# A change to a kernel

A Trainium2 kernel in raw Bass. Each change is traced through the code before it is run; then its result is given, and at the end why.

## The inputs

From the reference program:

~~~python
D_MODEL = 1024
BATCH = 1
SEQ = 256
DEPTH = 2
HEAD_DIM = 64
ROPE_DIM = HEAD_DIM // 4
ROPE_THETA = 500000.0
N_FOX_HEADS = 8
N_DSA_HEADS = 8
N_MOBA_HEADS = D_MODEL // HEAD_DIM
DSA_KV_RANK = 128
DSA_NOPE_DIM = HEAD_DIM - ROPE_DIM
DSA_V_DIM = HEAD_DIM
N_IDX_HEADS = 4
IDX_DIM = 64
DSA_TOPK_MAX = 256
MOBA_BLOCK = 256
MOBA_TOPB_MAX = 3
D_FF = 2816
CONV_WIDTH = 3
Q_BLOCK = 128
MOBA_Q_CHUNK = 16
EPS = 1e-6
N_EVEN = (DEPTH + 1) // 2
N_ODD = DEPTH // 2
FOX_WIDTH = N_FOX_HEADS * HEAD_DIM
DSA_WIDTH = N_DSA_HEADS * HEAD_DIM
EVEN_SIZES = (FOX_WIDTH, FOX_WIDTH, FOX_WIDTH, N_FOX_HEADS, DSA_WIDTH, DSA_KV_RANK, ROPE_DIM,
              N_IDX_HEADS * IDX_DIM, IDX_DIM, N_IDX_HEADS)
EVEN_IN_DIM = sum(EVEN_SIZES)
ODD_IN_DIM = 3 * N_MOBA_HEADS * HEAD_DIM
DEPTH_2 = 1
CHUNK = 64
QBLK = 128
P_DIM = 256
MLA_HEADS = 8
Q_LORA = 256
KV_LORA = 128
NOPE_D = 64
ROPE_D = 32
V_D = 64
ROPE_THETA_2 = 10000.0
ML_HEADS = 4
ML_HD = 128
ML_W = ML_HEADS * ML_HD
CONV_K = 4
def setup_inputs(seed=0):
    out = dict(first_inputs(seed))
    for name, value in second_inputs(seed + 1).items():
        if name != "x":
            out[name + "_2"] = value
    return out
def setup_inputs(seed=0):
    import zlib
    import numpy as np
    out = dict(_drawn_inputs(seed))
    spreads = {}
    factors = {'g_ckv': 4.686,
     'conv_b': 3.63,
     'q_norm_g_2': 3.416,
     'kv_norm_g_2': 2.883,
     'b_igate_2': 200.0,
     'b_router_group_2': 38.053,
     'b_router_expert_2': 15.023,
     'norm_ple_g_2': 68.219,
     'conv_b_2': 4.767,
     'mh_norm_g_2': 3.902,
     'ml_skip_2': 6.017,
     'norm_ffn_g_2': 3.465}
    for name, (base, spread) in spreads.items():
        noise = np.random.default_rng([zlib.crc32(name.encode()), seed]).standard_normal(out[name].shape)
        drawn = base * np.exp(spread * noise) if base else spread * noise
        out[name] = __import__('jax').numpy.asarray(drawn.astype(out[name].dtype))
    for name, factor in factors.items():
        out[name] = (out[name] * factor).astype(out[name].dtype)
    return out
~~~

## The kernel

This version passes the check below. Parts that the changes do not touch are left out, as marked.

~~~python
from contextlib import ExitStack
from itertools import chain, product
import numpy as np
import concourse.bass as bass
from concourse import mybir
ALU = mybir.AluOpType
ACT = mybir.ActivationFunctionType
F32 = mybir.dt.float32
F32R = mybir.dt.float32r
I32 = mybir.dt.int32
AX = mybir.AxisListType.X
P = 128
S = 256
DM = 1024
NEG = -1.0e30
LOW = -3.0e38
EPS = 1e-6
C_ID, C_U, C_ONE = 0, 128, 256
# ... lines 19 to 22 left out
C_W = 1278
# ... lines 24 to 48 left out
        self.sem, self.n = sem, 0
    def inc(self, ins):
        self.n += 1
        ins.then_inc(self.sem, 1)
        return self.n
# ... lines 54 to 59 left out
    def wait_ge(self, sem, value):
        if self.seen.get(sem.name, 0) < value:
            self.seen[sem.name] = value
            self.e.wait_ge(sem, value)
class Count:
    def __init__(self, sem):
        self.sem, self.n, self.at = sem, 0, {}
    def inc(self, ins, *name):
        self.n += 1
        self.at[name] = self.n
        ins.then_inc(self.sem, 1)
def build(nc, A, out):
    with ExitStack() as ctx:
        def sb(name, shape, dt=F32):
            return ctx.enter_context(nc.sbuf_tensor(name, shape, dt))
        def sem(name):
            return ctx.enter_context(nc.semaphore(name))
        bank = [ctx.enter_context(nc.psum_tensor(f"ps{i}", [P, 512], F32)) for i in range(8)]
        full = [sem(f"full{i}") for i in range(8)]
        drained = [sem(f"drained{i}") for i in range(8)]
# ... lines 80 to 82 left out
        xs = sb("xs", [P, 2, DM])
        mix = xs
        cst = sb("cst", [P, C_W])
# ... lines 86 to 99 left out
        st = sb("st", [P, 64])
        rin = sb("rin", [P, 16])
# ... lines 102 to 117 left out
        def opened(*shapes):
            room = ExitStack()
            stages[0] += 1
            return [room] + [room.enter_context(nc.sbuf_tensor(f"{n}_{stages[0]}", sh, dt)) for n, sh, dt in shapes]
# ... lines 122 to 159 left out
        r1, ScT, S_, xg, smr, ringx, ysh, ysl, xh, xl, w10, wt10 = opened(
            ("ScT", [P, 4, S], F32R), ("S_", [P, 2, 2, S], F32R), ("xg", [P, 2, 8, S], F32), ("smb", [P, 3, 384], F32),
            ("ringx", [P, NX, UW], F32), ("ysh", [P, DM], F32R), ("ysl", [P, DM], F32R), ("xh", [P, 2, DM], F32R),
            ("xl", [P, 2, DM], F32R), ("w10", [P, 2, 10, 10], F32R), ("wt10", [P, 2, 2, 10], F32))
        hT = xg[:, 1, :, :]
        r1.close()
        r1, _, gfl, gw2, _, gw3, hhp, hlp, sg, gw0 = opened(
            ("gap0", [P, DM], F32), ("gfl", [P, DM], F32), ("gw2", [P, 2, 1024], F32R), ("gap1", [P, 2048 + 1152], F32),
            ("gw3", [P, 10, 1024], F32R), *HH, ("sg", [P, 2, 1024], F32), ("gw0", [P, 4, 1024], F32R))
        r1.close()
        gate_w = [(gw0[:, 2 * c], gw0[:, 2 * c + 1]) for c in range(2)] + [(gw2[:, 0], gw2[:, 1])]
        gate_w += [(gw3[:, 2 * c], gw3[:, 2 * c + 1]) for c in range(5)]
        ple = gfin
        slot = [ring[:, i, :] for i in range(NU)] + [ringx[:, i, :] for i in range(NX)] + [xs[:, :, :].rearrange("p t d -> p (t d)")]
        XS = NU + NX
        units, chunks = [], []
        def unit(name, *parts):
            units.append((name, parts))
            return len(units) - 1
        def cols_of(W, n0, width):
            return [unit(None, (lambda v: v[:, 0:4 * width].rearrange("p (k n) -> p k n", k=4),
                                W[c * 512:(c + 1) * 512, n0:n0 + width].rearrange("(k p) n -> p k n", p=P)))
# ... lines 182 to 227 left out
        u_um = unit("um", *[((lambda v, j=j: v[:, j * 512:(j + 1) * 512].rearrange("p (h e) -> p h e", h=4)),
                             A[n][0].rearrange("h d e -> d h e")) for j, n in enumerate(("w_mq_2", "w_mk_2", "w_mv_2"))])
        c_outm = split_of(rows_of(A["w_o_2"][0], 8), 1024)
        u_ple = unit("ple", (lambda v: v.rearrange("p (k n) -> p k n", k=2),
# ... lines 232 to 239 left out
        for of_i in members:
            for g, nm in enumerate(("w_gate_e_2", "w_up_e_2")):
# ... lines 242 to 250 left out
        before = {}
        order = list(range(NU))
        for u, (_, parts) in enumerate(units):
# ... lines 254 to 261 left out
            landed[k] += 16 * len(parts)
# ... lines 263 to 270 left out
        s_sq, s_var, s_std, s_rstd = sem("squares"), sem("variance"), sem("std"), sem("rstd")
# ... lines 272 to 274 left out
        s_xn = sem("x_normed")
# ... lines 276 to 279 left out
        s_ropep, s_mask, s_idx = sem("roped_pool"), sem("dsa_mask"), sem("index_added")
        s_nb, s_p, s_pv = sem("max_ready"), sem("probs_ready"), sem("pv_done")
        s_rs, s_pn = sem("sums_inverted"), sem("probs_normed")
        s_mhi, s_cva, s_sil, s_ffh, s_ff = sem("mix_hi"), sem("conv_act"), sem("silu"), sem("ff_hi"), sem("ff_split")
        s_low, s_gq, s_ft = sem("low_part"), sem("g_scaled"), sem("ff_product")
        s_cqn, s_kr, s_xmz = sem("cq_normed"), sem("k_rope_set"), sem("xm_pad")
        s_xcp, s_xc, s_ab, s_mlw, s_den, s_em = (sem("conv2_ready"), sem("xc_ready"), sem("ab_ready"),
                                                 sem("ml_weights"), sem("den_ready"), sem("exp_m"))
        s_hm, s_mlo, s_mlh, s_mls = sem("hm_ready"), sem("mlo_ready"), sem("mlo_hi"), sem("mlo_split")
        s_hsb, s_hma = sem("hm_scale"), sem("hm_ready_act")
# ... lines 290 to 296 stand in the diff
        later, col = [], {}
        def small(dst, src):
            later.append((dst, src))
        def rows(name, tile, at, ap2d):
            n = ap2d.shape[0]
            small(cvr[at:at + n, tile, :], ap2d)
            col[name] = (tile, at)
            return at + n
        def rw(v):
            return v.rearrange("(r c) -> r c", c=P)
# ... lines 307 to 313 left out
        at = rows("np2", 0, at, rw(A["norm_ple_g_2"][0]))
# ... lines 315 to 325 left out
        small(cst[:, C_MA:], A["const"][:, C_MA:])
# ... lines 327 to 341 left out
        turns, use = [0] * 8, {}
        rot = [0]
        def filled(q, *name):
            b, n = use[name]
            q.wait_ge(full[b], n + 1)
            return bank[b]
        def emptied(q, *name):
            b, n = use[name]
            q.wait_ge(drained[b], n + 1)
        def of(sems, *name):
            return sems[use[name][0]]
# ... lines 353 to 363 left out
        dv = xs[:, :, 512:1024]
# ... lines 365 to 426 left out
        RV = {n: i + 1 for i, n in enumerate(("an0", "ckn", "fn0", "an1", "fn1", "nm2", "cq", "mln", "nf2", "np2", "fin0", "fin1"))}
        SQ = {"an0": 2, "fn0": 4, "an1": 6, "fn1": 8, "nm2": 11, "nf2": 12, "np2": 13, "fin0": 14}
        hsplit = {"an0": 0, "fn0": 8, "an1": 16, "fn1": 24, "nm2": 32, "np2": 40}
        rcol = {"an0": 0, "fn0": 2, "an1": 4, "fn1": 6, "mid": 8, "nm2": 10, "nf2": 12, "np2": 14}
        def rinv_of(name, t):
            return rin[:, rcol[name] + t:rcol[name] + t + 1]
# ... lines 433 to 436 left out
        for n in ("mla", "ml"):
            G[n] = [32 + i for i, (a, _) in enumerate(order2) if a == n]
        SP = {g: g + 1 for g in range(32)}
        SP.update({g: 33 + h for h, g in enumerate(G["mla"])})
        out_at = ((8, 8, 9, 10, 12, 13, 15, 16, 18, 19, 20), range(13, 21), range(11, 15))
        z_steps = (-1, -1, 2, 4, 6, 8, 9, 10)
        def tensor(e):
            q = Waits(e)
            used = Count(w_used)
            def claim(b, *name):
                n = turns[b]
                turns[b] += 1
                use[name] = (b, n)
                if n:
                    q.wait_ge(drained[b], n)
                return bank[b]
            rotation = [4, 5, 6, 7]
            def take(*name):
                rot[0] += 1
                return claim(rotation[rot[0] % len(rotation)], *name)
            def mm(o, l, r, start, stop):
                return e.matmul(o, l, r, start=start, stop=stop)
            def tr(o, i):
                n = i.shape[0]
                return e.transpose(o, i, cst[0:n, C_ID:C_ID + n])
            def to_T(name, srcs):
                for i in range(0, len(srcs), 2):
                    b = take(name, i // 2)
                    part = srcs[i:i + 2]
                    M = part[0](0).shape[1]
                    for j, f in enumerate(part):
# ... lines 468 to 492 left out
            def weights(c, h_, l_, n=None):
                q.wait_ge(w_split, c + 1)
                width = chunks[c][2]
# ... lines 496 to 679 left out
            def value_pair(name, bt, vals, ptb):
                def f(h):
# ... lines 682 to 688 left out
                    if j:
                        w.then_inc(of(full, name, n), 1)
                        done = (of(full, name, n), use[name, n][1] + 1)
                    else:
                        pvd.inc(w, name, n)
                        done = (s_pv, pvd.n)
# ... lines 695 to 697 left out
            def cumsum(name, v, n):
# ... lines 699 to 701 left out
                mm(b[:, n:2 * n], cst[:, C_U:C_U + P], v[:, 1, :], False, True).then_inc(of(full, name), 1)
# ... lines 703 to 784 left out
            half = [slice(64 * (h % 2), 64 * (h % 2) + 64) for h in range(8)]
# ... lines 786 to 1087 left out
            def embed(t, n):
                b = claim(2 * t + n, "ple", t, n)
                for k in range(2):
                    w = mm(b[:, :], ppT[:, k, t * P:(t + 1) * P], up[:, k, n * 512:(n + 1) * 512], k == 0, k == 1)
                w.then_inc(of(full, "ple", t, n), 1)
# ... lines 1093 to 1096 left out
            mm(b[:, 0:32], cst[:, C_U:C_U + P], msk[:, 0, :], True, True)
            mm(b[:, 32:64], cst[:, C_ONE:C_ONE + P], msk[:, 0, :], True, False)
            mm(b[:, 32:64], cst[:, C_U:C_U + P], msk[:, 1, :], False, True)
            mm(b[:, 64:96], cst[:, C_ONE:C_ONE + P], msk[:, 0, :], True, False)
            mm(b[:, 64:96], cst[:, C_ONE:C_ONE + P], msk[:, 1, :], False, True).then_inc(of(full, "rank"), 1)
            embed(1, 1)
            unit_done[u_ple] = (of(full, "ple", 1, 1), use["ple", 1, 1][1] + 1)
            def gather(g, part):
                if part == 0:
                    q.wait_ge(s_sel, g + 1)
                for m in range(2 * part, 2 * part + 2):
                    b = take("xg", g, m)
                    for k in (2 * m, 2 * m + 1):
                        for n_, (v, t) in enumerate(((xh, 0), (xh, 1), (xl, 0), (xl, 1))):
# ... lines 1111 to 1128 left out
            def twos(i):
                m = list(enumerate(members[i]))
                return [m[a:a + 2] for a in range(0, len(m), 2)]
            def gate_up(i):
# ... lines 1133 to 1152 left out
                for h, e_ in twos(i)[-1]:
                    unit_done[u_gu[1, e_]] = (of(full, "gu", i), use["gu", i][1] + 1)
# ... lines 1155 to 1161 left out
            def down(i):
# ... lines 1163 to 1181 left out
                for h, e_ in twos(i)[-1]:
                    unit_done[u_dn[e_]] = (of(full, "dn", i, 1), use["dn", i, 1][1] + 1)
            ysc = Count(s_ys)
            def scatter(i):
                emptied(q, "ScT", i // 2)
                for n in range(2):
                    emptied(q, "dn", i, n)
                    for t in range(2):
                        b = claim(2 * t + n, "moe", t, n) if i == 0 else bank[2 * t + n]
                        for v in (ysh, ysl):
                            w = mm(b[:, :], ScT[:, i % 4, t * P:(t + 1) * P], v[:, n * 512:(n + 1) * 512],
                                   i == 0 and v is ysh, i == 9 and v is ysl)
# ... lines 1194 to 1197 left out
            for part in range(2):
                q.wait_ge(s_xlo, 3 + part)
                gather(0, part)
# ... lines 1201 to 1209 left out
                if i >= 1:
                    scatter(i - 1)
                down(i)
            scatter(9)
            def tail():
                for i, t in product(range(4), range(2)):
                    emptied(q, "moe", t, i // 2)
                    if t == 0:
                        take("np2", i)
                    for k in (2 * i, 2 * i + 1):
# ... lines 1220 to 1228 stand in the diff
                        emptied(q, "np2", k // 2)
                    else:
# ... lines 1231 to 1237 stand in the diff
                for t in range(2):
# ... lines 1239 to 1248 stand in the diff
            hi = [0]
            def act(o, i, f, **kw):
                return e.activation(o, i, f, **kw)
            def copy(o, i):
                return e.activation(o, i, ACT.Copy)
            def split_hi(upto, h2):
                while hi[0] < upto:
                    c = hi[0]
                    u, half, n, _ = chunks[c]
                    src = unit_in(q, u)[:, half * n:(half + 1) * n]
# ... lines 1259 to 1265 left out
            def warm():
                act(st[:, 62:63], cst[:, C_ONE:C_ONE + 1], ACT.Sqrt)
            def roots(name, n, rows, junk):
                for i, v in enumerate(rows):
                    act(junk[:, i, :], v, ACT.Square, accum_out=st[:, i:i + 1]).then_inc(s_sq, 1)
                q.wait_ge(s_var, RV[name])
                act(st[:, 16:16 + n], st[:, 8:8 + n], ACT.Sqrt).then_inc(s_std, 1)
            def norm_T(name, hh, c0=None, h2=None):
                if c0 is not None and name != "an0":
                    split_hi(c0 + 1, h2)
                emptied(q, *(("cv0",) if name == "an0" else ("cv", 0)))
                for i in range(4):
                    if c0 is None and i % 2 == 0:
                        continue
                    b = filled(q, name, i)
                    for j in range(2):
                        k = 2 * i + j
                        w = act(hh[:, k, :], b[:, j * S:(j + 1) * S], ACT.Copy,
                                scale=gmid[:, k:k + 1] if name == "nm2" else gain(name, k))
                        if c0 is not None:
# ... lines 1286 to 1290 left out
                if c0 is not None:
                    split_hi(c0 + 3, h2)
            def probs(g, h, scale, smb, pb):
# ... lines 1294 to 1296 left out
                act(pb[:, g % 3, 0:P], smb[:, g % 3, 0:P], ACT.Exp, scale=scale, bias=nbb[:, 0, h:h + 1],
                    accum_out=rs[:, 0, h:h + 1])
                act(pb[:, g % 3, P:384], smb[:, g % 3, P:384], ACT.Exp, scale=scale, bias=nbb[:, 1, h:h + 1],
                    accum_out=rs[:, 1, h:h + 1]).then_inc(s_p, 1)
# ... lines 1301 to 1303 left out
            def normed(g, h, pb, count):
                q.wait_ge(s_rs, count)
                act(pb[:, g % 3, 0:P], pb[:, g % 3, 0:P], ACT.Copy, scale=rsi[:, 0, h:h + 1])
                act(pb[:, g % 3, P:384], pb[:, g % 3, P:384], ACT.Copy, scale=rsi[:, 1, h:h + 1]).then_inc(s_pn, 1)
# ... lines 1308 to 1317 left out
            def tok_evac(name, dst, norm, width=512):
                b = filled(q, name, 1)
                act(dst, b[:, 0:width], ACT.Copy, scale=rinv_of(norm, 1)).then_inc(of(drained, name, 1), 1)
            e.dma_start(x[:, 1, :], A["x"][0, P:S, :]).then_inc(s_x1, 16)
            q.wait_ge(s_one, 1)
            act(st[:, 59:60], st[:, 58:59], ACT.Copy)
# ... lines 1324 to 1326 left out
            def side0():
# ... lines 1328 to 1334 left out
                q.wait_ge(s_var, RV["ckn"])
                act(st[:, 16:18], st[:, 8:10], ACT.Sqrt).then_inc(s_std, 1)
# ... lines 1337 to 1368 left out
            def even_evac(i):
                for t in range(2):
                    b, r = filled(q, ("even", i), t), rinv_of("an0", t)
                    if i == 0:
                        q.wait_ge(s_rstd, RV["an0"])
                        act(big1[:, t, 1536:1544], b[:, 476:484], ACT.Copy, scale=r)
                        w = act(big1[:, t, 2048:2524], b[:, 0:476], ACT.Copy, scale=r)
                    elif i < 3:
                        w = act((qa, ka)[i - 1][:, t, :, 0:64], b[:, :].rearrange("p (h d) -> p h d", d=64), ACT.Copy, scale=r)
                    elif i == 3:
                        w = act(big1[:, t, 1024:1536], b[:, :], ACT.Copy, scale=r)
                    else:
                        w = act(big1[:, t, 1544:2048], b[:, 0:504], ACT.Copy, scale=r)
# ... lines 1382 to 1388 left out
            roots("an0", 2, [x[:, t, :] for t in range(2)], xs)
# ... lines 1390 to 1405 left out
            for i in range(21):
# ... lines 1407 to 1409 left out
                if h is not None and h < 8:
# ... lines 1411 to 1416 left out
                if h is not None:
                    evac_P(h, ptb1)
                h = head_at.get(i)
                if h is not None:
# ... lines 1421 to 1442 left out
            def ffn(l):
# ... lines 1444 to 1457 left out
                def gate(s):
# ... lines 1459 to 1480 left out
            q.wait_ge(s_rstd, RV["an1"])
# ... lines 1482 to 1524 left out
            act(junk[:, 0, :], x[:, 0, :], ACT.Square, accum_out=st[:, 0:1]).then_inc(s_sq, 1)
            split_hi(c_in2[0] + 4, wh)
            act(junk[:, 1, :], x[:, 1, :], ACT.Square, accum_out=st[:, 1:2]).then_inc(s_sq, 1)
            split_hi(c_in2[0] + 5, wh)
            q.wait_ge(s_y0, 1)
            act(junk[:, 2, :], xs[:, 0, :], ACT.Square, accum_out=st[:, 2:3]).then_inc(s_sq, 1)
            q.wait_ge(s_var, RV["nm2"])
            act(st[:, 16:20], st[:, 8:12], ACT.Sqrt).then_inc(s_std, 1)
            q.wait_ge(s_rstd, RV["nm2"])
            split_hi(c_in2[0] + 6, wh)
            tok_evac("pj", pj[:, 1, :], "nm2", 424)
            def side2():
                q.wait_ge(s_var, RV["cq"])
                act(st[:, 16:20], st[:, 8:12], ACT.Sqrt).then_inc(s_std, 1)
# ... lines 1539 to 1541 left out
                for c in range(3):
                    b = filled(q, "cqT", c // 2)
                    w = act(cqT[:, c, :], b[:, (c % 2) * S:(c % 2 + 1) * S], ACT.Copy,
                            scale=gain("qn2", c) if c < 2 else gain("kvn2"))
# ... lines 1546 to 1556 left out
            for c in range(4):
                split_hi(c_in2[1] + c + 3, wh)
                next(side, None)
                if c < 2:
                    act(x[:, c, :], xs[:, c, :], ACT.Copy, scale=rinv_of("mid", c)).then_inc(s_xn, 1)
            for _ in side:
                pass
            for m in range(4):
                emptied(q, "xm", m)
                act(xcT[:, m, :], xmT[:, m, 3:259], ACT.Identity, scale=gain("cw2", 12 + m),
# ... lines 1567 to 1574 left out
            q.wait_ge(s_xn, 2)
# ... lines 1576 to 1583 left out
            act(st[:, 60:61], cst[:, C_ONE:C_ONE + 1], ACT.Exp)
            for h in range(4):
                b = filled(q, "mqk", h)
                copy(mq[:, h, :], b[:, 0:S])
                act(mk[:, h, :], b[:, S:2 * S], ACT.Copy, scale=float(128.0 ** -0.5)).then_inc(of(drained, "mqk", h), 1)
# ... lines 1589 to 1592 left out
            for i in range(15):
# ... lines 1594 to 1610 left out
                if i == 11:
# ... lines 1612 to 1615 left out
                    for h in range(4):
                        act(xcT[:, h, :], xcT[:, h, :], ACT.Copy, scale=gain("sk2", h))
                if i == 12:
# ... lines 1619 to 1621 left out
                    warm()
                if i == 13:
                    q.wait_ge(s_var, RV["mln"])
                    act(st[:, 16:24], st[:, 8:16], ACT.Sqrt).then_inc(s_std, 1)
                if i in out_at[2]:
                    next(outp)
                if i == 13:
                    q.wait_ge(s_hsb, 1)
                    for h in range(4):
                        w = act(hm[:, 1, h, :], hm[:, 1, h, :], ACT.Identity, scale=hsc[:, 1, h:h + 1], bias=hbi[:, 1, h:h + 1])
# ... lines 1632 to 1635 left out
            for h in range(4):
                act(gsz[:, h * S:(h + 1) * S], szT[:, h, :], ACT.Copy, scale=gain("mh2", h)).then_inc(s_gsz, 1)
# ... lines 1638 to 1643 left out
            warm()
# ... lines 1645 to 1649 left out
            act(xg[:, 0, 0:4, :].rearrange("p k s -> p (k s)"), x[:, 0, :], ACT.Square, accum_out=st[:, 0:1]).then_inc(s_sq, 1)
            q.wait_ge(s_var, RV["nf2"])
            act(st[:, 16:18], st[:, 8:10], ACT.Sqrt).then_inc(s_std, 1)
            copy(xhk[:, 1], xk[:, 1]).then_inc(s_xhi, 1)
            act(st[:, 62:63], cst[:, C_ONE:C_ONE + 1], ACT.Exp)
            def gather(g, part):
                m = 2 * part + 1
# ... lines 1657 to 1659 left out
                for k in (2 * m, 2 * m + 1):
                    w = act(xg[:, g % 2, k, :], b[:, (k % 2) * S:(k % 2 + 1) * S], ACT.Copy, scale=gnf[:, k:k + 1])
# ... lines 1662 to 1671 left out
            def gate_hi(c):
                u, half, n, _ = chunks[c_gate[0] + c]
                copy(gate_w[c][0], unit_in(q, u)[:, half * n:(half + 1) * n]).then_inc(w_hi, 1)
            for t, n in ((0, 0), (0, 1), (1, 0)):
                evac(ple[:, t, n * 512:(n + 1) * 512], "ple", t, n)
            evac(ple[:, 1, 512:1024], "ple", 1, 1)
            q.wait_ge(s_smi, 1)
            act(scr[:, 640:650], scr[:, 640:650], ACT.Exp).then_inc(s_sme, 1)
            for part in range(2):
                gather(0, part)
            for i in range(10):
# ... lines 1683 to 1688 left out
                act(fs[:, i % 2, :], b[:, 0:S], ACT.Silu, scale=rsl[:, i:i + 1]).then_inc(s_msil, 1)
# ... lines 1690 to 1699 left out
                for n in range(2):
# ... lines 1701 to 1703 left out
                    act(ysh[:, n * 512:(n + 1) * 512], b[:, :], ACT.Copy, scale=wsl[:, i:i + 1]).then_inc(s_yh, 1)
            for c in range(3):
                gate_hi(c)
            def tail():
                gate_hi(3)
                for i in range(4):
                    b = filled(q, "np2", i)
                    for j in range(2):
                        k = 2 * i + j
                        act(hhp[:, k, :], b[:, j * S:(j + 1) * S], ACT.Copy, scale=gain("np2", k)).then_inc(s_hh, 1)
# ... lines 1714 to 1737 stand in the diff
            own = own_d
            lo = [0]
            def tt(o, a, b, op):
                own.hold(q)
                return e.tensor_tensor(o, a, b, op)
            def ts(o, i, s1, s2, o1, o2=None):
                own.hold(q)
                if o2 is None:
                    return e.tensor_scalar(o, i, s1, None, o1)
                return e.tensor_scalar(o, i, s1, s2, o1, o2)
            def stt(o, a, s, b, o1, o2):
                own.hold(q)
                return e.scalar_tensor_tensor(out=o, in0=a, scalar=s, in1=b, op0=o1, op1=o2)
            def ttr(o, a, b, o1, o2, init, ac):
                own.hold(q)
                return e.tensor_tensor_reduce(out=o, in0=a, in1=b, scale=1.0, scalar=init, op0=o1, op1=o2, accum_out=ac)
# ... lines 1754 to 1756 left out
            def red(o, i, op):
                own.hold(q)
                return e.tensor_reduce(o, i, AX, op)
            def rcp(o, i):
                own.hold(q)
                return e.reciprocal(o, i)
# ... lines 1763 to 1765 left out
            def split_lo(upto, h2, l2):
                while lo[0] < upto:
                    c = lo[0]
                    u, half, n, _ = chunks[c]
                    q.wait_ge(w_hi, c + 1)
                    tt(l2[:, c % 3, 0:n], slot[place[u][0]][:, half * n:(half + 1) * n], h2[:, c % 3, 0:n].bitcast(F32),
                       ALU.subtract).then_inc(w_split, 1)
                    lo[0] += 1
            def rinv(name, n, width, o):
                ts(st[:, 8:8 + n], st[:, 0:n], 1.0 / width, EPS, ALU.mult, ALU.add).then_inc(s_var, 1)
                q.wait_ge(s_std, RV[name])
                rcp(o, st[:, 16:16 + n]).then_inc(s_rstd, 1)
                q.wait_ge(s_rstd, RV[name])
            def norm_T(name, hh, hl=None, c0=None, h2=None, l2=None):
                if hl is not None:
                    split_lo(c0 + 1, h2, l2)
                for i in range(4):
                    if hl is None and i % 2:
                        continue
                    b = filled(q, name, i)
                    for j in range(2):
# ... lines 1787 to 1789 left out
                        if hl is None:
                            w = ts(hh[:, k, :], src, gg, None, ALU.mult)
                        else:
                            q.wait_ge(s_hh, hsplit[name] + 2 * i + 2)
                            w = stt(hl[:, k, :], src, gg, hh[:, k, :].bitcast(F32), ALU.mult, ALU.subtract)
# ... lines 1795 to 1798 left out
                if hl is not None:
                    split_lo(c0 + 3, h2, l2)
                if name == "nf2":
                    own.inc(ttr(xg[:, 0, 4:8, :].rearrange("p k s -> p (k s)"), x[:, 1, :], x[:, 1, :], ALU.mult, ALU.add, 0.0,
                                st[:, 1:2]))
                if name not in ("nm2", "nf2"):
                    q.wait_ge(s_sq, SQ[name])
                    rinv(name, 2, DM, rin[:, rcol[name]:rcol[name] + 2])
            def diagonal(name):
                for t in range(2):
                    w = ts(dg[:, t * P:(t + 1) * P], ID, rinv_of(name, t), None, ALU.mult)
                w.then_inc(s_dg, 1)
            def tok_evac(name, dst, norm, width=512):
                b = filled(q, name, 0)
                ts(dst, b[:, 0:width], rinv_of(norm, 0), None, ALU.mult).then_inc(of(drained, name, 0), 1)
# ... lines 1814 to 1819 left out
            def rope(v, H, half, c, s, area):
                t1, t2 = v[:, :, :, 0:half], v[:, :, :, half:2 * half]
                a = [z[:, 0:2 * H * half].rearrange("p (t h d) -> p t h d", t=2, d=half) for z in area]
                cb = c.unsqueeze(2).to_broadcast([P, 2, H, half])
                sb_ = s.unsqueeze(2).to_broadcast([P, 2, H, half])
# ... lines 1825 to 1844 left out
            def maxima(g, h, mask, scale, smb):
# ... lines 1846 to 1848 left out
                own.inc(ttr(smb[:, g % 3, 0:P], b[:, 0:P], mask[:, 0:P], ALU.add, ALU.max, LOW, mxb[:, 0, h:h + 1]))
                ttr(smb[:, g % 3, P:384], b[:, P:384], mask[:, P:384], ALU.add, ALU.max, LOW,
                    mxb[:, 1, h:h + 1]).then_inc(of(drained, "s", g), 1)
                emptied(q, "s", g)
                ts(nbb[:, :, h:h + 1], mxb[:, :, h:h + 1], -scale, None, ALU.mult).then_inc(s_nb, 1)
            def inverted(g, h):
                q.wait_ge(s_p, SP[g])
                return rcp(rsi[:, :, h:h + 1], rs[:, :, h:h + 1])
            def normed(g, h, pb):
                own.inc(inverted(g, h))
                for c, t in ((slice(0, P), 0), (slice(P, 384), 1)):
# ... lines 1860 to 1871 left out
            def angles():
                for t in range(2):
                    own.inc(ts(ang[:, t, 0:8], cst[:, C_F1:C_F1 + 8], posf[:, 0, t:t + 1], None, ALU.mult))
                    own.inc(ts(ang[:, t, 8:24], cst[:, C_F2:C_F2 + 16], posf[:, 1, t:t + 1], None, ALU.mult))
# ... lines 1876 to 1880 left out
                c1 = 6.28125
                c2 = round((2 * np.pi - c1) * 2 ** 21) / 2 ** 21
                c3 = 2 * np.pi - c1 - c2
                for i in range(2):
                    own.inc(stt(rr[:, i], kk[:, i], -c1, ang[:, :, :], ALU.mult, ALU.add))
                own.inc(stt(rr[:, :, :, :], kk[:, :, :, :], -c2, rr[:, :, :, :], ALU.mult, ALU.add))
                own.inc(stt(rr[:, :, :, :], kk[:, :, :, :], -float(c3), rr[:, :, :, :], ALU.mult, ALU.add))
# ... lines 1888 to 1894 left out
            def side0():
# ... lines 1896 to 1899 left out
                for tile, n in enumerate(CVN):
# ... lines 1901 to 1921 left out
                ts(st[:, 8:10], st[:, 0:2], 1.0 / 128, EPS, ALU.mult, ALU.add).then_inc(s_var, 1)
# ... lines 1923 to 1930 left out
                q.wait_ge(s_std, RV["ckn"])
                rcp(st[:, 24:26], st[:, 16:18]).then_inc(s_rstd, 1)
                q.wait_ge(s_rstd, RV["ckn"])
# ... lines 1934 to 2064 left out
            def ffn(l):
# ... lines 2066 to 2092 left out
                def gate(s):
# ... lines 2094 to 2160 left out
            tt(xs[:, 0, :], x[:, 0, :], gfin[:, 0, :], ALU.mult).then_inc(s_y0, 1)
# ... lines 2162 to 2168 left out
            stt(st[:, 10:12], st[:, 8:10], EPS, st[:, 10:12], ALU.mult, ALU.add).then_inc(s_var, 1)
            q.wait_ge(s_std, RV["nm2"])
            rcp(rin[:, 8:12], st[:, 16:20]).then_inc(s_rstd, 1)
            q.wait_ge(s_rstd, RV["nm2"])
# ... lines 2173 to 2256 left out
            def hm_steps():
# ... lines 2258 to 2279 left out
                ts(st[:, 8:16].rearrange("p (t h) -> p t h", t=2), bnv, EPS, None, ALU.add).then_inc(s_var, 1)
                yield
                q.wait_ge(s_std, RV["mln"])
                rcp(st[:, 24:32], st[:, 16:24]).then_inc(s_rstd, 1)
                q.wait_ge(s_rstd, RV["mln"])
                own.inc(tt(hsc, st[:, 24:32].rearrange("p (t h) -> p t h", t=2), deni, ALU.mult))
                stt(hbi, bnm, -0.5, hsc, ALU.mult, ALU.mult).then_inc(s_hsb, 1)
# ... lines 2287 to 2297 left out
            for i in range(15):
# ... lines 2299 to 2323 left out
                if i == 10:
                    q.wait_ge(s_xn, 2)
# ... lines 2326 to 2355 left out
            ts(st[:, 8:10], st[:, 0:2], 1.0 / DM, EPS, ALU.mult, ALU.add).then_inc(s_var, 1)
            x_lo(0, 0)
            q.wait_ge(s_std, RV["nf2"])
            rcp(rin[:, 12:14], st[:, 16:18]).then_inc(s_rstd, 1)
            x_lo(0, 1)
            q.wait_ge(s_rstd, RV["nf2"])
            b = filled(q, "route")
            for t in range(2):
                w = stt(rl_[:, t, 0:36], b[:, 36 * t:36 * t + 36], rinv_of("nf2", t), brt[:, :], ALU.mult, ALU.add)
# ... lines 2365 to 2367 left out
            own.inc(red(mt, lgr, ALU.max))
            tt(es[:, :, 0:4], lgr, bc(mt, 4), ALU.subtract)
            own.inc(tt(goh, lgr, bc(mt, 4), ALU.is_equal))
            own.inc(tt(goh, goh, cst[:, C_DS:C_DS + 4].unsqueeze(1).to_broadcast([P, 2, 4]), ALU.mult))
            own.inc(red(mt, goh, ALU.max))
# ... lines 2373 to 2385 left out
            io32 = cst[:, C_IO:C_IO + 32].unsqueeze(1).to_broadcast([P, 2, 32])
# ... lines 2387 to 2404 left out
            def select(g):
# ... lines 2406 to 2408 left out
                for t in range(2):
                    w = tt(S_[:, g % 2, t, :].rearrange("p (e c) -> p e c", e=n),
                           cst[:, C_IO + 1:C_IO + 1 + S // n].unsqueeze(1).to_broadcast([P, n, S // n]),
                           (keyp if g else key)[:, t, at:at + n].unsqueeze(2).to_broadcast([P, n, S // n]), ALU.is_equal)
                w.then_inc(s_sel, 1)
            def sort(rnd):
                o = slice(8 * rnd, 8 * rnd + 8)
# ... lines 2416 to 2422 left out
                e.max_index(ids[:, o], top32[:, o], src).then_inc(s_sort, 1)
                q.wait_ge(s_sort, rnd + 1)
# ... lines 2425 to 2436 left out
            def gate_lo(c):
                u, half, n, _ = chunks[c_gate[0] + c]
                q.wait_ge(w_hi, c_gate[0] + c + 1)
                tt(gate_w[c][1], slot[place[u][0]][:, half * n:(half + 1) * n], gate_w[c][0].bitcast(F32),
                   ALU.subtract).then_inc(w_split, 1)
            def gather(g, part):
                m = 2 * part
# ... lines 2444 to 2452 left out
            own.inc(stt(cnt, b[:, 64:96], 32.0, cst[:, C_DS + 4:C_DS + 36], ALU.mult, ALU.add))
            red(tot, b[:, 64:64 + NS], ALU.max).then_inc(of(drained, "rank"), 1)
# ... lines 2455 to 2458 left out
            red(k12[:, :, 0], sel, ALU.add)
            own.inc(red(k12[:, :, 1], wres, ALU.add))
            gather(0, 1)
            q.wait_ge(s_sme, 1)
            red(mt, es[:, :, 0:4], ALU.add)
# ... lines 2464 to 2468 left out
            own.inc(rcp(w12[:, :, 0], w12[:, :, 0]))
# ... lines 2470 to 2473 left out
            own.inc(cp(w3[:, :, :, 4], rin[:, 12:14].unsqueeze(2).to_broadcast([P, 2, 10])))
# ... lines 2475 to 2481 left out
            for i in range(10):
# ... lines 2483 to 2486 left out
                stt(fa[:, i % 2, :], b[:, S:2 * S], rsl[:, i:i + 1], fs[:, i % 2, :], ALU.mult,
# ... lines 2488 to 2496 left out
                if i == 2:
# ... lines 2498 to 2506 left out
                    own.inc(red(tot, over, ALU.max))
                    ts(flag, tot, 0.0, None, ALU.is_gt).then_inc(s_flag, 1)
                for n in range(2):
                    c = slice(n * 512, (n + 1) * 512)
                    b = filled(q, "dn", i, n)
                    q.wait_ge(s_yh, 2 * i + n + 1)
                    stt(ysl[:, c], b[:, :], wsl[:, i:i + 1], ysh[:, c].bitcast(F32), ALU.mult,
# ... lines 2514 to 2522 left out
            for n, t in product(range(2), range(2)):
# ... lines 2524 to 2526 left out
            gate_lo(0)
            def tail():
                for i in range(4):
                    b = filled(q, "np2", i)
                    for j in range(2):
                        k = 2 * i + j
                        q.wait_ge(s_hh, hsplit["np2"] + 2 * i + 2)
                        w = stt(hlp[:, k, :], b[:, j * S:(j + 1) * S], gain("np2", k), hhp[:, k, :].bitcast(F32), ALU.mult,
                                ALU.subtract)
# ... lines 2536 to 2570 stand in the diff
            area = [[v[:, 1, i * 256:(i + 1) * 256] for i in range(4)] for v in (sA1, sA2)]
            def tt(o, a, b, op):
                own_p.hold(q)
                return e.tensor_tensor(o, a, b, op)
            def rope(v, H, area, half=8, at=0):
                t1, t2 = v[:, :, :, 0:half], v[:, :, :, half:2 * half]
                a = [z[:, 0:2 * half * H].rearrange("p (t h d) -> p t h d", t=2, d=half) for z in area]
                cb, sb_ = (z[:, :, at:at + half].unsqueeze(2).to_broadcast([P, 2, H, half]) for z in (cosT, sinT))
                own_p.inc(tt(a[0], t1, cb, ALU.mult))
                own_p.inc(tt(a[1], t2, sb_, ALU.mult))
# ... lines 2581 to 2596 left out
            for n, i in enumerate((0, 1, 3, 4)):
# ... lines 2598 to 2605 left out
            e.tensor_tensor(xs[:, 1, :], x[:, 1, :], gfin[:, 0, :], ALU.mult).then_inc(s_y1, 1)
# ... lines 2607 to 2616 left out
        def sync(e):
            q = Waits(e)
            e.dma_start(x[:, 0, :], A["x"][0, 0:P, :]).then_inc(s_x0, 16)
            e.dma_start(cst[:, 0:C_MA], A["const"][:, 0:C_MA]).then_inc(s_c0, 16)
            last_chunk = {u: c for c, (u, _, _, final) in enumerate(chunks) if final}
            found = {}
            for u, (name, parts) in enumerate(units):
# ... lines 2624 to 2629 left out
                if e_ >= NS:
                    q.wait_ge(s_sort, (e_ - NS) // 8 + 1)
# ... lines 2632 to 2635 left out
                elif before[u] is not None:
# ... lines 2637 to 2646 left out
                for view, src in parts:
                    e.dma_start(view(slot[k]), src(found[e_]) if e_ >= NS else src).then_inc(loaded[k], 16)
                if u == 1:
                    for dst, src in later[:n_early]:
                        e.dma_start(dst, src).then_inc(s_c, 16)
                if u == NU - 1:
                    for dst, src in later[n_early:]:
                        e.dma_start(dst, src).then_inc(s_cl, 16)
            filled(q, "wsl", 4)
            e.dma_start(gfl[:, :], A["final_norm_g_2"].partition_broadcast(P)).then_inc(s_gf, 16)
            ask(e, "SP")
# ... lines 2658 to 2665 stand in the diff
        g_w = [sem(f"general_w{i}") for i in range(3)]
        wb = [ring[:, i, :] for i in range(NU) if i not in [place[u_gate + j][0] for j in range(4)]]
        asked = {}
        def ask(e, who):
            e.wait_ge(s_flag, 1)
            asked[who] = e.value_load(flag[0:1, :], min_val=0, max_val=1)
        def normed_x(e):
            with e.If(asked["DVE"] > 0):
                for t in range(2):
                    e.tensor_scalar(out=xs[:, t, :], in0=x[:, t, :], scalar1=rinv_of("nf2", t), scalar2=None,
                                    op0=ALU.mult).then_inc(g_xs, 1)
                e.wait_ge(g_xs, 2)
        def general(e, who):
            b, n = use["moe", 1, 1]
# ... lines 2680 to 2690 left out
        def general_pe(e):
            e.wait_ge(g_xs, 2)
            for i in range(4):
                for j in range(4):
                    k, t = 2 * i + j // 2, j % 2
                    w = e.transpose(bank[4 + i][:, j * P:(j + 1) * P], xs[:, t, k * P:(k + 1) * P], ID)
                w.then_inc(g_pe, 1)
            e.wait_ge(g_act, 4)
            for n in range(32):
                if n:
                    e.wait_ge(g_dve, 6 * n)
                for m in range(2):
                    for g in range(2):
                        e.wait_ge(g_w[g], 16 * (n + 1))
                        v = wb[g].rearrange("p (k n) -> p k n", k=8)
                        for k in range(8):
                            w = e.matmul(bank[4 + m][:, g * S:(g + 1) * S], v[:, k, m * P:(m + 1) * P], hT[:, k, :],
# ... lines 2708 to 2712 left out
                for t in range(2):
                    for h in range(2):
                        for k in range(2):
                            w = e.matmul(bank[2 * t + h][:, :], fa[:, k, t * P:(t + 1) * P], vd[:, k, h * 512:(h + 1) * 512],
                                         start=(k == 0), stop=(k == 1))
                        w.then_inc(g_pe, 1)
        def general_act(e):
            for i in range(4):
                e.wait_ge(g_pe, i + 1)
                for j in range(2):
                    w = e.activation(hT[:, 2 * i + j, :], bank[4 + i][:, j * S:(j + 1) * S], ACT.Copy,
                                     scale=gain("nf2", 2 * i + j))
                w.then_inc(g_act, 1)
            for n in range(32):
                if n:
                    e.wait_ge(g_dve, 6 * n)
                for m in range(2):
                    e.wait_ge(g_pe, 4 + 8 * n + 2 * m + 2)
                    e.activation(fs[:, m, :], bank[4 + m][:, 0:S], ACT.Silu).then_inc(g_act, 1)
        def general_dve(e):
            for n in range(32):
                for m in range(2):
                    e.wait_ge(g_act, 4 + 2 * n + m + 1)
                    e.tensor_tensor(fa[:, m, :], bank[4 + m][:, S:2 * S], fs[:, m, :], ALU.mult).then_inc(g_dve, 1)
                for t in range(2):
                    for h in range(2):
                        o = x[:, t, h * 512:(h + 1) * 512]
                        e.wait_ge(g_pe, 4 + 8 * n + 4 + 2 * t + h + 1)
                        e.scalar_tensor_tensor(out=o, in0=bank[2 * t + h][:, :], scalar=wres[:, t, n:n + 1], in1=o,
                                               op0=ALU.mult, op1=ALU.add).then_inc(g_dve, 1)
        def general_sp(e):
            for n in range(32):
                if n:
                    e.wait_ge(g_pe, 4 + 8 * n)
                for i, name in enumerate(("w_gate_e_2", "w_up_e_2", "w_down_e_2")):
# ... lines 2748 to 2771 left out
def kernel(**inputs):
# ... lines 2773 to 2781 left out
    out = nc.dram_tensor("out_0_dram", (1, S, DM), F32, kind="ExternalOutput").ap()
# ... lines 2783 to 2785 left out
~~~

## The check

Each version is built for the chip and then run in the instruction-level simulator with its race detector on. The run must end, and the outputs must be finite and agree with the reference within bounds. A version can fail by a data race, a semaphore race, a deadlock, NaN or inf, wrong values, a read of memory that it has not written, or a refusal by the build. The simulator fills memory that was never written with NaN and refuses most reads of bytes that still belong to an earlier tile.

## Change 1, to the kernel above

~~~diff
--- before.py
+++ after.py
@@ -290,7 +290,7 @@
         s_cv2, s_sz, s_gsz = sem("conv2_first"), sem("z_silu"), sem("z_gain")
         s_xhi, s_xlo, s_smi, s_sme = (sem("moe_x_hi"), sem("moe_x_lo"), sem("softmax_in"), sem("softmax_exp"))
         s_msk, s_wt, s_sel, s_flag = sem("top2"), sem("moe_w"), sem("selected"), sem("flag_ready")
-        s_sort = sem("experts_sorted")
+        s_sort, s_xna = sem("experts_sorted"), sem("x_normed_act")
         s_wsl, s_msil, s_yh, s_ys = sem("slot_w"), sem("moe_silu"), sem("y_hi"), sem("y_scattered")
         s_sg, s_sgm = sem("gate_sig"), sem("gate_mul")
         own_d, own_a, own_p = Own(sem("dve_own")), Own(sem("act_own")), Own(sem("pool_own"))
@@ -1220,9 +1220,9 @@
                         w = tr(bank[use["np2", i][0]][:, (k % 2) * S + t * P:(k % 2) * S + (t + 1) * P], x[:, t, k * P:(k + 1) * P])
                     if t == 1:
                         w.then_inc(of(full, "np2", i), 1)
-                def gate_step(n, t, k, part):
+                def gate_step(n, t, k, part, c0=0, c1=512):
                     c = 4 * n + k // 2
-                    h, l = (v[:, k % 2 * 512:(k % 2 + 1) * 512] for v in gate_w[c])
+                    h, l = (v[:, k % 2 * 512 + c0:k % 2 * 512 + c1] for v in gate_w[c])
                     if part == 2:
                         q.wait_ge(w_split, c_gate[0] + c + 1)
                     elif part == 1:
@@ -1231,7 +1231,7 @@
                         q.wait_ge(w_hi, c_gate[0] + c + 1)
                         q.wait_ge(s_hh, hsplit["np2"] + k + 1)
                     v = (hhp, hlp, hhp)[part]
-                    w = mm(bank[use[("gate", n), t][0]][:, :], v[:, k, t * P:(t + 1) * P], (h, h, l)[part],
+                    w = mm(bank[use[("gate", n), t][0]][:, c0:c1], v[:, k, t * P:(t + 1) * P], (h, h, l)[part],
                            k + part == 0, k == 7 and part == 2)
                     if k == 7 and part == 2:
                         w.then_inc(of(full, ("gate", n), t), 1)
@@ -1239,10 +1239,12 @@
                     claim(2 * t, ("gate", 0), t)
                 for part, t, k in product(range(3), range(2), range(8)):
                     gate_step(0, t, k, part)
-                for t in range(2):
-                    claim(2 * t + 1, ("gate", 1), t)
-                    for part, k in product(range(3), range(8)):
-                        gate_step(1, t, k, part)
+                claim(1, ("gate", 1), 0)
+                for part, k in product(range(3), range(8)):
+                    gate_step(1, 0, k, part)
+                claim(3, ("gate", 1), 1)
+                for j, part, k in product(range(2), range(3), range(8)):
+                    gate_step(1, 1, k, part, 256 * j, 256 * j + 256)
             either(e, "PE", q, Own(None), tail)
         def scalar(e):
             q = Waits(e)
@@ -1714,24 +1716,24 @@
                 for c in range(4, 8):
                     gate_hi(c)
                 act(xs[:, 0, :], x[:, 0, :], ACT.Square, accum_out=st[:, 0:1]).then_inc(s_sq, 1)
-                def root(name, n):
-                    q.wait_ge(s_var, RV[name])
-                    act(st[:, 16:16 + n], st[:, 8:8 + n], ACT.Sqrt).then_inc(s_std, 1)
-                def sigmoid(t, n):
-                    b = filled(q, ("gate", n), t)
-                    act(sg[:, t, n * 512:(n + 1) * 512], b[:, :], ACT.Sigmoid,
-                        scale=rinv_of("np2", t)).then_inc(of(drained, ("gate", n), t), 1)
-                root("np2", 2)
+                def sigmoid(t, n, j=None):
+                    if j != 1:
+                        filled(q, ("gate", n), t)
+                    b = bank[use[("gate", n), t][0]]
+                    c0, c1 = (0, 512) if j is None else (256 * j, 256 * j + 256)
+                    if j == 1:
+                        q.wait_ge(full[use[("gate", n), t][0]], use[("gate", n), t][1] + 2)
+                    act(sg[:, t, n * 512 + c0:n * 512 + c1], b[:, c0:c1], ACT.Sigmoid, scale=rinv_of("np2", t)).then_inc(s_sg, 1)
+                act(st[:, 61:62], cst[:, C_ONE:C_ONE + 1], ACT.Sigmoid)
                 q.wait_ge(s_rstd, RV["np2"])
                 for t, n in ((0, 0), (1, 0), (0, 1)):
                     sigmoid(t, n)
                 q.wait_ge(s_sgm, 3)
                 act(xs[:, 0, :], x[:, 0, :], ACT.Square, accum_out=st[:, 0:1]).then_inc(s_sq, 1)
-                root("fin0", 1)
-                act(st[:, 61:62], cst[:, C_ONE:C_ONE + 1], ACT.Sigmoid)
-                sigmoid(1, 1)
-                warm()
-                root("fin1", 1)
+                for j in range(2):
+                    sigmoid(1, 1, j)
+                q.wait_ge(s_rstd, RV["fin1"])
+                act(xs[:, 1, 0:512], sg[:, 1, 0:512], ACT.Copy, scale=st[:, 25:26]).then_inc(s_xna, 1)
             either(e, "ACT", q, own_a, tail)
         def vector(e):
             q = Waits(e)
@@ -2536,35 +2538,36 @@
                     w.then_inc(of(drained, "np2", i), 1)
                 for c in range(1, 8):
                     gate_lo(c)
+                def root(name, n, width, o):
+                    own.inc(ts(st[:, 8:8 + n], st[:, 0:n], 1.0 / width, None, ALU.mult))
+                    ts(o, st[:, 8:8 + n], EPS, -0.5, ALU.add, ALU.mult).then_inc(s_rstd, 1)
+                    q.wait_ge(s_rstd, RV[name])
                 own.inc(ttr(xs[:, 1, :], x[:, 1, :], x[:, 1, :], ALU.mult, ALU.add, 0.0, st[:, 1:2]))
                 q.wait_ge(s_sq, SQ["np2"])
-                rinv("np2", 2, DM, rin[:, 14:16])
-                def gated(t, n):
-                    c = slice(n * 512, (n + 1) * 512)
-                    emptied(q, ("gate", n), t)
-                    emptied(q, "ple", t, n)
-                    own.inc(tt(sg[:, t, c], sg[:, t, c], ple[:, t, c], ALU.mult))
-                    tt(x[:, t, c], x[:, t, c], sg[:, t, c], ALU.add).then_inc(s_sgm, 1)
-                def half(n):
-                    c = slice(n * 512, (n + 1) * 512)
-                    q.wait_ge(s_sgm, 3 + n)
-                    own.inc(ttr(xs[:, 1, c], x[:, 1, c], x[:, 1, c], ALU.mult, ALU.add, 0.0, st[:, 1 + n:2 + n]))
-                def last(t, n, width):
-                    c = slice(n * 512, n * 512 + width)
-                    stt(xs[:, t, c], x[:, t, c], st[:, 24 + t:25 + t], gfl[:, c], ALU.mult, ALU.mult).then_inc(s_xn, 1)
+                root("np2", 2, DM, rin[:, 14:16])
+                def gated(t, c0, c1, upto):
+                    q.wait_ge(s_sg, upto)
+                    own.inc(tt(sg[:, t, c0:c1], sg[:, t, c0:c1], ple[:, t, c0:c1], ALU.mult))
+                    tt(x[:, t, c0:c1], x[:, t, c0:c1], sg[:, t, c0:c1], ALU.add).then_inc(s_sgm, 1)
+                def squares(c0, c1, j, upto):
+                    q.wait_ge(s_sgm, upto)
+                    own.inc(ttr(xs[:, 1, c0:c1], x[:, 1, c0:c1], x[:, 1, c0:c1], ALU.mult, ALU.add, 0.0, st[:, j:j + 1]))
                 q.wait_ge(s_gf, 16)
-                for t, n in ((0, 0), (1, 0), (0, 1)):
-                    gated(t, n)
-                half(0)
+                gated(0, 0, 512, 1)
+                gated(1, 0, 512, 2)
+                gated(0, 512, 1024, 3)
+                squares(0, 512, 1, 2)
                 q.wait_ge(s_sq, SQ["fin0"])
-                rinv("fin0", 1, DM, st[:, 24:25])
-                last(0, 0, DM)
-                gated(1, 1)
-                half(1)
-                own.inc(tt(st[:, 0:1], st[:, 1:2], st[:, 2:3], ALU.add))
-                rinv("fin1", 1, DM, st[:, 25:26])
-                for n in range(2):
-                    last(1, n, 512)
+                root("fin0", 1, DM, st[:, 24:25])
+                stt(xs[:, 0, :], x[:, 0, :], st[:, 24:25], gfl[:, :], ALU.mult, ALU.mult).then_inc(s_xn, 1)
+                own.inc(tt(sg[:, 1, 0:512], x[:, 1, 0:512], gfl[:, 0:512], ALU.mult))
+                gated(1, 512, 768, 4)
+                squares(512, 768, 2, 4)
+                gated(1, 768, 1024, 5)
+                squares(768, 1024, 3, 5)
+                own.inc(red(st[:, 0:1], st[:, 1:4], ALU.add))
+                root("fin1", 1, DM, st[:, 25:26])
+                stt(xs[:, 1, 512:1024], x[:, 1, 512:1024], st[:, 25:26], gfl[:, 512:1024], ALU.mult, ALU.mult).then_inc(s_xn, 1)
             either(e, "DVE", q, own, tail)
         def gpsimd(e):
             q = Waits(e)
@@ -2658,8 +2661,8 @@
             with e.If(asked["SP"] > 0):
                 general(e, "SP")
             od = out[0].rearrange("(t p) d -> p t d", p=P)
-            for i, (t, n, width) in enumerate(((0, 0, DM), (1, 0, 512), (1, 512, 512))):
-                q.wait_ge(s_xn, 3 + i)
+            for t, n, width, sem_, upto in ((0, 0, DM, s_xn, 3), (1, 0, 512, s_xna, 1), (1, 512, 512, s_xn, 4)):
+                q.wait_ge(sem_, upto)
                 e.dma_start(od[:, t, n:n + width], xs[:, t, n:n + width]).then_inc(s_out, 16)
             e.wait_ge(s_out, 48)
         g_pe, g_act, g_dve, g_xs = sem("general_pe"), sem("general_act"), sem("general_dve"), sem("general_x_normed")
~~~

### Trace

1. Hunks in order.
 - Semaphores: adds `s_xna` beside `s_sort`.
 - PE `gate_step`: takes `c0, c1`, which slice the weight columns and the bank columns.
 - PE loop: `("gate", 1)` at t=0 stays whole in bank 1. At t=1, bank 3 is filled in two 256-column halves.
 - ACT tail: drops `root` and its Sqrt work, makes `sigmoid` count on `s_sg`, splits the last sigmoid, and adds a Copy into `xs[:, 1, 0:512]` counted on `s_xna`.
 - DVE tail: replaces `rinv` with a new DVE-only `root`; `gated`, `squares` and the last products are recut; `st` columns 0 to 3, 8, 9, 24, 25, `rin[:, 14:16]`, `sg`, `x`, `xs` and `gfl` are touched.
 - SP: output DMAs wait on `(s_xn, 3)`, `(s_xna, 1)` and `(s_xn, 4)`.

2. PE slices. For n=1, t=1, k=0, j=0 the weight slice is 0:256 and the output is bank 3, columns 0:256. For k=7, j=1 the weight slice is 512+256 to 512+512, which is 768:1024, and the output is 256:512. The widths agree. With start at `k + part == 0` and stop at k=7, part 2, each half is a group of 24 matmuls. Does the second half's start harm the first? The Trainium skill's PSUM page says the flag clears written-bits over the bank and not the data, and the first half is already complete, so its values remain. This closes on values.

3. Counts on `full[3]`. `claim(3, ("gate", 1), 1)` records (3, n). The k=7, part 2 increment now fires twice, at n+1 and n+2. `filled` waits n+1 for j=0, and j=1 waits n+2. Both increments come from one PE queue, whose matmuls complete in program order. No later claim of bank 3 is printed in the tail. The count closes.

4. Bank overlap. After n+1, ACT may run `act(sg[...], b[:, 0:256], ACT.Sigmoid ...)` on bank 3 while PE writes columns 256:512 of the same bank and the same quadrants. Does a line order these? PE waits for nothing from ACT between the halves. ACT first passes `q.wait_ge(s_sgm, 3)` and a Square over 1024 columns, which can delay it but is not an order against j=1. The PSUM page says disjoint columns of one bank and quadrant still collide. So this is a hazard that depends on the schedule: the bytes themselves are disjoint, and whether the accesses meet depends on time. It stays open as a possible fault.

5. `s_sg` counts. The order of sigmoids is (0,0), (1,0), (0,1), (1,1) j=0, (1,1) j=1, giving 1 to 5. The DVE calls pass 1, 2, 3, 4, 5. No other use of `s_sg` is printed. `s_sgm` goes 1, 2, 3, 4, 5 in the same order; ACT waits 3; `squares` wait 2, 4, 5, each after the matching `gated`. Closed. The first `squares(0, 512, 1, 2)` reads x[:, 1, 0:512], which the second `gated` wrote.

6. Removed `emptied` waits. `gated` no longer waits for `"ple"`. ACT writes `ple` with `evac` before the experts loop, on the strict-FIFO ACT queue, and DVE waits on `s_yh` and `s_sg` increments that ACT issues much later. The order holds through ACT's queue. The `drained` increments for gate banks are gone together with their only printed waits. Closed.

7. `s_rstd`, `s_var` and `s_std`. RV gives np2 = 10, fin0 = 11, fin1 = 12. The new `root` increments `s_rstd` once each time, so 10, 11 and 12 are met. ACT waits 10 before its sigmoids and 12 before the Copy. The dropped `s_var` and `s_std` increments lose their waits in the same change. No cycle appears: ACT's wait for `s_sgm` 3 needs only `s_sg` 1 to 3; DVE's wait for `SQ["fin0"]` = 14 needs the Square after that. Closed.

8. Arithmetic of `root`. The old `rinv` computed `ts(st[:, 8:8 + n], st[:, 0:n], 1.0 / width, EPS, ALU.mult, ALU.add)`, then ACT took Sqrt and `rcp` inverted it: 1/sqrt(ms + EPS). The new one computes ms by a multiply with 1/width and then runs `ts(o, st[:, 8:8 + n], EPS, -0.5, ALU.add, ALU.mult)`. The helper passes s1=EPS with o1=add and s2=-0.5 with o2=mult. The result is (ms + EPS) × (-0.5). Is an inverse square root formed somewhere after? `rinv_of("np2", t)` goes straight into the sigmoid's scale, and `st[:, 24:25]`, `st[:, 25:26]` go straight into the final products. Nothing else follows. For ms = 1 the value is -0.5 where 1 is due; for ms = 4 it is -2 where 0.5 is due. The sign is always wrong, because ms + EPS is positive. This is finite and certain.

9. Effect on the output. The sigmoid sees a scaled argument of the opposite sign, so x is wrong after the gate; then `stt(xs[:, 0, :], x[:, 0, :], st[:, 24:25], gfl[:, :], ALU.mult, ALU.mult)` multiplies every element by a negative factor. All 256 rows are affected. No division or root remains that could make NaN from a negative number.

10. Remaining accesses. ACT's Copy reads `sg[:, 1, 0:512]`, written by `own.inc(tt(sg..., x..., gfl...))`; its own count is behind the held DVE instructions that lead to `s_rstd` 12. The same chain covers the junk writes of `squares` into `xs[:, 1, 0:512]`. The last `stt` writes 512:1024, disjoint from the Copy. `red(st[:, 0:1], st[:, 1:4], ALU.add)` reads three columns written by `squares` with j = 1, 2, 3. The `s_xn` count was 2 and rises to 3 and 4, matching SP. Three DMAs give 48. All the changed ACT and DVE operands are fp32 in SBUF, apart from the PSUM reads on ACT. Closed.

11. Weighing. The bank 3 overlap of step 4 depends on timing and touches disjoint columns, so it is only possible. The add-then-multiply of step 8 is wrong on every schedule, and nothing found stops the run from ending with finite numbers. The forecast is a finished run whose outputs have the wrong sign and size.

Verdict before the run: it gives wrong values (chance of passing: 2 in 100).

### Result

The version failed with a data race.

~~~text
PsumBankConflict: PSUM bank conflict (core 0): Activation READ(ps3) and the earlier PE WRITE(ps3) both use PSUM bank 3, partitions 0-31, and nothing orders them: the earlier instruction is PE instruction #4731 and engine Activation is only synchronized with PE instructions through #4712.
Prior Instruction I-5679 :  PE Matmult out=[dt.float32@ps3_set+256:[[512, 128], [1, 256]]] in=[dt.float32r@gw3_15_set+5376:[[10240, 128], [1, 256]], dt.float32r@hh_15_set+640:[[2048, 128], [1, 128]]] start_tensor_calc=False stop_tensor_calc=False tile_size=(128, 128) tile_position=(0, 0) 
Current Instruction I-9114 : ACT Activation wait:S[full3]>=30 out=[dt.float32@sg_15_set+1536:[[2048, 128], [1, 256]]] in=[dt.float32@ps3_set:[[512, 128], [1, 256]], 0, dt.float32@rin_set+15:[[16, 128], [1, 1]], 0] func=ActivationFunctionType.Sigmoid  update:S[gate_sig]++1
~~~

## Trying a fix

Step 4 found it: the Sigmoid on `ps3`, holding `full3` >= 30, knows PE only through #4712, while #4731 writes `ps3` from column 256. The second half needs its own bank; drained `np2` banks offer one. Step 8's multiply needs a power of -0.5.

~~~diff
--- before.py
+++ after.py
@@ -1232,8 +1232,8 @@
                         q.wait_ge(s_hh, hsplit["np2"] + k + 1)
                     v = (hhp, hlp, hhp)[part]
-                    w = mm(bank[use[("gate", n), t][0]][:, c0:c1], v[:, k, t * P:(t + 1) * P], (h, h, l)[part],
+                    w = mm(bank[use[("gate", n + c0 // 256), t][0]][:, c0:c1], v[:, k, t * P:(t + 1) * P], (h, h, l)[part],
                            k + part == 0, k == 7 and part == 2)
                     if k == 7 and part == 2:
-                        w.then_inc(of(full, ("gate", n), t), 1)
+                        w.then_inc(of(full, ("gate", n + c0 // 256), t), 1)
                 for t in range(2):
                     claim(2 * t, ("gate", 0), t)
@@ -1244,4 +1244,5 @@
                     gate_step(1, 0, k, part)
                 claim(3, ("gate", 1), 1)
+                take(("gate", 2), 1)
                 for j, part, k in product(range(2), range(3), range(8)):
                     gate_step(1, 1, k, part, 256 * j, 256 * j + 256)
@@ -1718,10 +1719,6 @@
                 act(xs[:, 0, :], x[:, 0, :], ACT.Square, accum_out=st[:, 0:1]).then_inc(s_sq, 1)
                 def sigmoid(t, n, j=None):
-                    if j != 1:
-                        filled(q, ("gate", n), t)
-                    b = bank[use[("gate", n), t][0]]
+                    b = filled(q, ("gate", n + (j or 0)), t)
                     c0, c1 = (0, 512) if j is None else (256 * j, 256 * j + 256)
-                    if j == 1:
-                        q.wait_ge(full[use[("gate", n), t][0]], use[("gate", n), t][1] + 2)
                     act(sg[:, t, n * 512 + c0:n * 512 + c1], b[:, c0:c1], ACT.Sigmoid, scale=rinv_of("np2", t)).then_inc(s_sg, 1)
                 act(st[:, 61:62], cst[:, C_ONE:C_ONE + 1], ACT.Sigmoid)
@@ -2541,5 +2538,5 @@
                 def root(name, n, width, o):
                     own.inc(ts(st[:, 8:8 + n], st[:, 0:n], 1.0 / width, None, ALU.mult))
-                    ts(o, st[:, 8:8 + n], EPS, -0.5, ALU.add, ALU.mult).then_inc(s_rstd, 1)
+                    ts(o, st[:, 8:8 + n], EPS, -0.5, ALU.add, ALU.pow).then_inc(s_rstd, 1)
                     q.wait_ge(s_rstd, RV[name])
                 own.inc(ttr(xs[:, 1, :], x[:, 1, :], x[:, 1, :], ALU.mult, ALU.add, 0.0, st[:, 1:2]))
~~~

Bank 3 now holds only columns 0:256 of the last gate, and ACT reads the other half from a rotation bank after that bank's own single `full` increment. Its `drained` count was met by the `np2` evacuation, so no cycle appears. The power restores 1/sqrt(ms + EPS). What remains is whether the build takes `ALU.pow`, and whether a left-out line or a later ordering gap in the recut tail hides another fault; both look unlikely. Chance of passing: 85 in 100.

The patched version was refused by the build.

~~~text
DOES NOT COMPILE: (TensorScalarPtr: I-12050)Source Kernel "kernel:"File "kernel.py",line 1746 [INTERNAL_ERROR] [NCC_IXCG864] ISA check failed
 6# 0x00005558CF0BA59B in bin/walrus_driver
[cut]
~~~

### A second try, on top of the first

The build stopped before the simulator, so this run does not test the bank repair; the power introduced in the first try is what fell short. The message is cut, but names a `TensorScalarPtr` at line 1746. Counted from the printed lines, with the patch's net three fewer, that is the two-operation `return e.tensor_scalar(o, i, s1, s2, o1, o2)` in `ts`. Its only new operation pair is `ALU.add` with `ALU.pow` from `root`; the others built before. The ISA check therefore likely refuses that pair. The change's multiply by -0.5 gives no inverse root either. The repair must supply 1/sqrt(ms + EPS) from accepted operations: `rinv` with an ACT Sqrt, as the passing kernel did. The bank split, column halves, recut products and ACT's Copy stay; only the DVE-only root is withdrawn.

~~~diff
--- before.py
+++ after.py
@@ -1722,4 +1722,8 @@
                     c0, c1 = (0, 512) if j is None else (256 * j, 256 * j + 256)
                     act(sg[:, t, n * 512 + c0:n * 512 + c1], b[:, c0:c1], ACT.Sigmoid, scale=rinv_of("np2", t)).then_inc(s_sg, 1)
+                def root(name, n):
+                    q.wait_ge(s_var, RV[name])
+                    act(st[:, 16:16 + n], st[:, 8:8 + n], ACT.Sqrt).then_inc(s_std, 1)
+                root("np2", 2)
                 act(st[:, 61:62], cst[:, C_ONE:C_ONE + 1], ACT.Sigmoid)
                 q.wait_ge(s_rstd, RV["np2"])
@@ -1728,6 +1732,8 @@
                 q.wait_ge(s_sgm, 3)
                 act(xs[:, 0, :], x[:, 0, :], ACT.Square, accum_out=st[:, 0:1]).then_inc(s_sq, 1)
+                root("fin0", 1)
                 for j in range(2):
                     sigmoid(1, 1, j)
+                root("fin1", 1)
                 q.wait_ge(s_rstd, RV["fin1"])
                 act(xs[:, 1, 0:512], sg[:, 1, 0:512], ACT.Copy, scale=st[:, 25:26]).then_inc(s_xna, 1)
@@ -2536,11 +2542,7 @@
                 for c in range(1, 8):
                     gate_lo(c)
-                def root(name, n, width, o):
-                    own.inc(ts(st[:, 8:8 + n], st[:, 0:n], 1.0 / width, None, ALU.mult))
-                    ts(o, st[:, 8:8 + n], EPS, -0.5, ALU.add, ALU.pow).then_inc(s_rstd, 1)
-                    q.wait_ge(s_rstd, RV[name])
                 own.inc(ttr(xs[:, 1, :], x[:, 1, :], x[:, 1, :], ALU.mult, ALU.add, 0.0, st[:, 1:2]))
                 q.wait_ge(s_sq, SQ["np2"])
-                root("np2", 2, DM, rin[:, 14:16])
+                rinv("np2", 2, DM, rin[:, 14:16])
                 def gated(t, c0, c1, upto):
                     q.wait_ge(s_sg, upto)
@@ -2556,5 +2558,5 @@
                 squares(0, 512, 1, 2)
                 q.wait_ge(s_sq, SQ["fin0"])
-                root("fin0", 1, DM, st[:, 24:25])
+                rinv("fin0", 1, DM, st[:, 24:25])
                 stt(xs[:, 0, :], x[:, 0, :], st[:, 24:25], gfl[:, :], ALU.mult, ALU.mult).then_inc(s_xn, 1)
                 own.inc(tt(sg[:, 1, 0:512], x[:, 1, 0:512], gfl[:, 0:512], ALU.mult))
@@ -2564,5 +2566,5 @@
                 squares(768, 1024, 3, 5)
                 own.inc(red(st[:, 0:1], st[:, 1:4], ALU.add))
-                root("fin1", 1, DM, st[:, 25:26])
+                rinv("fin1", 1, DM, st[:, 25:26])
                 stt(xs[:, 1, 512:1024], x[:, 1, 512:1024], st[:, 25:26], gfl[:, 512:1024], ALU.mult, ALU.mult).then_inc(s_xn, 1)
             either(e, "DVE", q, own, tail)
~~~

All operations are again forms that the passing kernel built. `s_var`, `s_std` and `s_rstd` each reach 10, 11 and 12 in order. ACT takes the `fin0` root before the last sigmoids and the `fin1` root before its Copy; DVE produces each variance without needing a later ACT step, so no cycle forms. The bank split meets the simulator for the first time, and a race in the recut tail could still show, which leaves a modest risk. Chance of passing: 89 in 100.

The patched version passed the check.

The run confirms that the bank split removes the race and that `rinv` with ACT's Sqrt gives right values; the patched version was not run on a chip. The patch cures the fault and gives up the DVE-only `root`. It was no rule that "Step 8's multiply needs a power of -0.5": Sqrt and `rcp` serve. Making PE wait for `s_sg` 4 before j=1 would also order bank 3, at the cost of that overlap (not run).

## Why change 1 failed

The rule comes from the message, and the result counts this PSUM bank conflict as a data race: two engines may not touch one bank and quadrant with nothing ordering them. Before the change, the bank's one increment of `full` came after its last matmul, so `filled` covered the whole bank. After it, the first half's increment lets ACT read columns 0:256 of bank 3, and nothing orders that read against PE's writes to columns 256:512.

The Trainium skill's PSUM page says such overlaps raise `PSUM_COLLISION` and mostly corrupt the read (not run).

The second rule is that the scale of an RMS norm, here `np2`, `fin0` and `fin1`, must be 1/sqrt(ms + EPS).

The trace in hindsight. Step 11 went wrong. Step 4 had the very pair and itself noted "PE waits for nothing from ACT between the halves", but graded it only as a hazard that depends on the schedule. Step 11 kept that grade, ranked the conflict below the `root` arithmetic and forecast a finished run. The check asks for an order, and values are compared only if the run ends.

Step 8 stands as arithmetic, but the race stopped the run before any value was compared. No run showed those wrong values alone. The patched version takes Sqrt on ACT again and meets the value check.

Step 6 dropped the `emptied(q, "ple", t, n)` waits. The patched version leaves them out too and passes with the race detector on, which supports that step's closing.

To carry over. When a PSUM bank is filled in parts and another engine drains the first part early, check for an order between that read and the later matmuls into the same bank and quadrant, disjoint columns included. Rank a missing order above a wrong value, since the race check can stop the run first.
